# A change to a kernel

A Trainium2 kernel in raw Bass. Each change is traced through the code before it is run; then its result is given, and at the end why.

## The inputs

From the reference program:

~~~python
D_MODEL = 1024
BATCH = 1
SEQ = 256
DEPTH = 2
RET_HEAD_DIM = 128
RET_WIDTH = D_MODEL // 2
RET_HEADS = RET_WIDTH // RET_HEAD_DIM
HGRN_HEAD_DIM = 128
HGRN_WIDTH = D_MODEL - RET_WIDTH
HGRN_HEADS = HGRN_WIDTH // HGRN_HEAD_DIM
MIX_WIDTH = RET_WIDTH + HGRN_WIDTH
IN_WIDTHS = [RET_WIDTH] * 4 + [HGRN_WIDTH] * 5
IN_COLS = sum(IN_WIDTHS)
RET_CHUNK = 128
HGRN_CHUNK = 64
ROPE_BASE = 10000.0
N_EXPERTS = 16
CAPACITY_FACTOR = 2
EXPERT_FF = 1024
NORM_EPS = 1e-6
GRID_W = 64
CTX_LEN = 256
N_MIXERS = 2
N_POOL_GROUPS = 4
POOL_WINDOWS = (2, 4, 8, 16)
POOL_GROUP_DIM = D_MODEL // N_POOL_GROUPS
HEAD_DIM = 128
N_Q_HEADS = D_MODEL // HEAD_DIM
N_KV_HEADS = 2
Q_PER_KV = N_Q_HEADS // N_KV_HEADS
QKV_DIM = (N_Q_HEADS + 2 * N_KV_HEADS) * HEAD_DIM
ROPE_THETA = 10000.0
Q_BLOCK = 128
D_FF = 4 * D_MODEL
N_MOD = 6
EPS = 1e-6
N_POOL_LAYERS = (DEPTH + 1) // 2
N_ATTN_LAYERS = DEPTH // 2
_drawn_inputs = setup_inputs
def setup_inputs(seed=0):
    out = dict(first_inputs(seed))
    for name, value in second_inputs(seed + 1).items():
        if name != "x":
            out[name + "_2"] = value
    return out
def setup_inputs(seed=0):
    import zlib
    import numpy as np
    out = dict(_drawn_inputs(seed))
    spreads = {}
    factors = {'ret_norm_g': 3.622,
     'hgrn_norm_g': 3.33,
     'lower_bounds': 7.72,
     'norm2_g': 2.814,
     'final_norm_g': 2.946,
     'g_mix_pre_2': 3.313,
     'g_mlp_post_2': 2.847,
     'g_q_2': 8.0,
     'g_k_2': 8.0,
     'g_mix_post_2': 5.041,
     'pool_scale_2': 2.768}
    for name, (base, spread) in spreads.items():
        noise = np.random.default_rng([zlib.crc32(name.encode()), seed]).standard_normal(out[name].shape)
        drawn = base * np.exp(spread * noise) if base else spread * noise
        out[name] = __import__('jax').numpy.asarray(drawn.astype(out[name].dtype))
    for name, factor in factors.items():
        out[name] = (out[name] * factor).astype(out[name].dtype)
    return out
~~~

## The kernel

This version passes the check below. Parts that the changes do not touch are left out, as marked.

~~~python
import itertools
from contextlib import ExitStack
import numpy as np
import concourse.bass as bass
from concourse import mybir
ALU = mybir.AluOpType
ACT = mybir.ActivationFunctionType
F32 = mybir.dt.float32
F32R = mybir.dt.float32r
BF16 = mybir.dt.bfloat16
U8 = mybir.dt.uint8
U32 = mybir.dt.uint32
AX = mybir.AxisListType
P = 128
D = 1024
KC = D // P
S = 256
NT = S // P
DEPTH = 2
# ... lines 20 to 22 left out
NEXP = 16
# ... lines 24 to 26 left out
NMOD = 6
NQ, NKV = 8, 2
EPS = 1e-6
HEAD_SCALE = float(P) ** -0.5
# ... lines 31 to 57 left out
GROUP = 4
NGROUP = NEXP // GROUP
# ... lines 60 to 68 left out
def build_program(nc, x, cols, w_in, w_out, w_router, w_gate, w_up, w_down, final_g, ctx_x, w_ada,
# ... lines 70 to 85 left out
    mods = place("mods", [P, DEPTH, NMOD * KC, 2])
    mod_gain = place("mod_gain", [P, DEPTH, 2, 2, KC])
    cT = place("silu_c", [P, KC, 32])
    ones = place("ones", [P, P])
    lb = place("lower_bound", [P, 3, DEPTH, H4])
    eps = place("eps", [P, 1])
    ssq = place("ssq", [P, 4])
    std = place("std", [P, 4])
    rinv = place("rinv", [P, 4])
# ... lines 95 to 165 left out
    x4 = place("x4", [P, NT, D])
    assert at[0] == first_at
    ys = place("y2", [P, NT, D])
    xs2 = place("xs2", [P, 2 * NT, D])
    xT2 = place("xT2", [P, KC, S])
# ... lines 171 to 176 left out
    dg = place("diag", [P, KC, P])
    rows = place("gate_rows", [P, 3, D])
# ... lines 179 to 217 left out
    def S_(name):
        if name not in sems:
            sems[name] = es.enter_context(nc.semaphore(name))
        return sems[name]
# ... lines 222 to 231 left out
    ident = K("ident")
# ... lines 233 to 267 left out
    def wait_landed(pe, name):
        slot, _, value = items[name]
        pe.wait_ge(landed[slot], value)
# ... lines 271 to 275 left out
    filled, frees, where_is, read_by = [0] * 8, [0] * 8, {}, {}
    def take(pe, name, bank, readers=1):
        if frees[bank]:
            pe.wait_ge(bank_free[bank], frees[bank])
        frees[bank] += readers
        read_by[name] = (bank_free[bank], frees[bank])
        where_is[name] = (bank, None, None)
        return psum[bank]
    def fill(ins, name):
        bank = where_is[name][0]
        filled[bank] += 1
        where_is[name] = (bank, bank_full[bank], filled[bank])
        ins.then_inc(bank_full[bank], 1)
# ... lines 289 to 291 left out
    def full(eng, name):
        bank, sem, value = where_is[name]
        eng.wait_ge(sem, value)
        return psum[bank]
    def freed(eng, name):
        eng.wait_ge(*read_by[name])
    def free(ins, name):
        ins.then_inc(bank_free[where_is[name][0]], 1)
# ... lines 300 to 302 left out
        slot, part = split_item(l, j)[0], slice(half * SLOT // 2, (half + 1) * SLOT // 2)
        return (ring[:, slot, part], w_high[:, (SPLITS * l + j) % 2, part],
                w_low[:, slot, part])
    class InTurn:
# ... lines 307 to 316 left out
        def then_inc(self, sem, n, value=None):
            self.ins.then_inc(sem, n)
            self.totals[id(sem)] = self.totals.get(id(sem), 0) + n
            self.mine = (sem, value or self.totals[id(sem)])
        def tick(self, _=None):
            self.then_inc(self.step, 1)
        def free(self, _, name):
            self.then_inc(read_by[name][0], 1, read_by[name][1])
# ... lines 325 to 329 left out
        part = slice(2 * b, 2 * b + 2)
# ... lines 331 to 336 left out
    def view(x, m, first, step, wide=True):
# ... lines 338 to 349 left out
    def _(pe):
        mm, turn = nc.tensor.matmul, nc.tensor.transpose
        turned = [None]
        def transposes(tag, src, ready, first=4):
            for t in range(NT):
                ready(t)
                for b in range(4):
                    bank = (first + b) % 8
                    ps = take(pe, (tag, b), bank) if t == 0 else psum[bank]
                    for c in (2 * b, 2 * b + 1):
                        at_ = (c % 2) * S + t * P
                        ins = turn(ps[:, at_:at_ + P], src(t)[:, c * P:(c + 1) * P], ident)
                    if t == NT - 1:
                        fill(ins, (tag, b))
            turned[0] = tag
        def wait_turned(c=KC - 1):
            freed(pe, (turned[0], c // 2))
        def rows_ready(name):
            seen = [0]
            def ready(t):
# ... lines 370 to 372 left out
        xs_ready, xs2_ready = rows_ready("xs_ready"), rows_ready("xs2_ready")
# ... lines 374 to 398 left out
        for l in range(DEPTH):
# ... lines 400 to 627 left out
            def turn_gates(g, half):
# ... lines 629 to 632 left out
                for k in range(2):
                    first = (GROUP - 2 * half - k) % GROUP
# ... lines 635 to 838 left out
            for e in range(NEXP):
                g, i = divmod(e, GROUP)
                gate_and_up(e)
                for part in range(2):
# ... lines 843 to 846 left out
                    elif i == 2 and g + 1 < NGROUP:
# ... lines 848 to 853 left out
                    late_ada(n)
                if e == max(LATE_AFTER) + 1:
                    late_columns(ADA_LATE[-1])
# ... lines 857 to 873 stand in the diff
            first = [items[("mlp", l, n)][0] for n in range(4)]
            base_h, base_o = hid_done[l], out_done[l]
            def parts(n, c):
                return [w.rearrange("p (c n) -> p c n", c=c)
                        for w in (w_high[:, n % 2, :], w_low[:, first[n], :])]
            pe.wait_ge(S_("x_split"), l + 1)
            pe.wait_ge(S_("x_split_by_pool"), l + 1)
            with pe.Fori(0, 4) as i:
                for b in range(2):
                    pe.wait_ge(S_("w_split"), 16 * i + (64 * l + 4 * b + 4))
                    wh, wl = parts(b, KC)
                    for j in range(4):
                        k = 4 * b + j
                        pe.wait_ge(S_("relu_ready"), i * 8 + (base_h + k + 1))
                        for c in range(KC):
                            part = slice(j * P, (j + 1) * P)
                            ins = product(psum[k % 2][:, 0:T], (wh[:, c, part], wl[:, c, part]),
                                          (x_high[:, c, 0:T], x_low[:, c, 0:T]), c == 0,
                                          c == KC - 1)
                        if j < 3:
                            ins.then_inc(S_("hidden_full"), 1)
                        else:
                            ins.then_inc(weights_used, 1)
                for b in range(2):
                    pe.wait_ge(S_("w_split"), 16 * i + (64 * l + 4 * b + 12))
                    wh, wl = parts(2 + b, 4)
                    pe.wait_ge(S_("hidden_ready"), i * 8 + (base_h + 2 + 4 * (b + 1)))
                    for t in range(tiles):
                        for half in range(2):
                            k = (b * tiles + t) * 2 + half
                            pe.wait_ge(S_("out_added"), i * (4 * tiles) + (base_o + k + 5))
                            for c in range(4):
                                row = slice(t * P, (t + 1) * P)
                                part = slice(half * 512, (half + 1) * 512)
                                ins = product(psum[2 + k % 4][:, :],
                                              (h_high[:, b, c, row], h_low[:, b, c, row]),
                                              (wh[:, c, part], wl[:, c, part]), c == 0, c == 3)
                            if (t, half) == (tiles - 1, 1):
# ... lines 912 to 918 stand in the diff
        for c in range(KC):
            name = ("pool_d", c // 2)
            ps = take(pe, name, 4 + c // 2) if c % 2 == 0 else ps
            for t in range(NT):
                ins = mm(ps[:, (c % 2) * S:(c % 2 + 1) * S],
                         xs2[:, t, c * P:(c + 1) * P], band[:, c // 2, t, :],
                         start=t == 0, stop=t == NT - 1)
            if c % 2:
                fill(ins, name)
        pe.wait_ge(S_("pool_w_ready"), 1)
        w = ring[:, items[("mix2", 0, 0)][0], 0:2048].rearrange("p (g k e) -> p g k e", g=4, k=2)
        for b in range(4):
            freed(pe, ("pool_d", b))
# ... lines 932 to 938 stand in the diff
                                 diffT[:, 2 * g + k, t * P:(t + 1) * P], w[:, g, k, :],
                                 start=k == 0, stop=k == 1)
                if (t, half) == (NT - 1, 1):
# ... lines 942 to 948 stand in the diff
        mlp(0)
        def project(t, n, name, bank, it, last):
            w = wait_landed(pe, it).rearrange("p (c n) -> p c n", c=KC)
            ps = take(pe, name, bank)
            for c in range(KC):
                ins = mm(ps[:, :], xT2[:, c, t * P:(t + 1) * P], w[:, c, :], start=c == 0,
                         stop=c == KC - 1)
            if last:
                fill_and_release(ins, name, it)
# ... lines 958 to 971 stand in the diff
            name = ("qT", pair)
            ps = take(pe, name, pair)
            for head in (2 * pair, 2 * pair + 1):
                for t in range(NT):
                    at_ = (head % 2) * S + t * P
                    ins = turn(ps[:, at_:at_ + P], qr[:, t, head * P:(head + 1) * P], ident)
            fill(ins, name)
        pe.wait_ge(S_("k_rot_ready"), NT)
        ps = take(pe, "kT", 4)
        for g in range(NKV):
            for t in range(NT):
                at_ = g * S + t * P
                ins = turn(ps[:, at_:at_ + P], kv[:, t, 0, g * P:(g + 1) * P], ident)
        fill(ins, "kT")
# ... lines 986 to 995 left out
        def turn_probs(u):
            name = ("pT", u)
            pe.wait_ge(S_("prob_ready"), u + 1)
            ps = take(pe, name, 2 + u % 2)
            for j in range(4):
                ins = turn(ps[:, j * P:(j + 1) * P], pr[:, u % 2, j * P:(j + 1) * P], ident)
            fill(ins, name)
        def values(head):
# ... lines 1004 to 1006 left out
            ps = take(pe, name, 4 + head % 2)
            g = head // 4
            for j in range(4):
                left = (kv[:, j, 1, g * P:(g + 1) * P] if j < NT
                        else cv[:, j - NT, g * P:(g + 1) * P])
                ins = mm(ps[:, 0:S], left, prT[:, j, :], start=j == 0, stop=j == 3)
# ... lines 1013 to 1018 stand in the diff
            if u and u % 2 == 0:
# ... lines 1020 to 1042 stand in the diff
        mlp(1)
    @block.scalar
    def _(act):
        turn = InTurn(act, "act_step")
        raw = nc.scalar.activation
        f, step, free = turn(raw), turn.tick, turn.free
# ... lines 1049 to 1052 left out
        def norm_stats(tiles, ready, src, junk, width=D, first=0):
            for t in range(tiles):
                ready(t)
                step(f(junk(t), src(t), ACT.Square, accum_out=ssq[:, first + t:first + t + 1]))
            cols_ = slice(first, first + tiles)
            f(std[:, cols_], ssq[:, cols_], ACT.Sqrt, bias=eps[:, :],
              scale=1.0 / width).then_inc(S_("std_ready"), 1)
        def odd_chunks(tag, out, gain, shift=None):
            for b in (1, 3):
                ps = full(act, (tag, b))
                for c in (2 * b, 2 * b + 1):
                    kw = {} if shift is None else {"bias": shift(c)}
                    at_ = (c % 2) * S
                    ins = f(out(c), ps[:, at_:at_ + S], ACT.Identity, scale=gain(c), **kw)
                    if c % 2 == 0:
                        step(ins)
                free(ins, (tag, b))
# ... lines 1070 to 1081 left out
        def high_item(l, j):
            slot, _, value = split_item(l, j)
# ... lines 1084 to 1086 left out
            act.wait_ge(landed[slot], value)
            for half in range(2):
                whole, high, _ = split_half(l, j, half)
                f(high, whole, ACT.Copy).then_inc(S_("mix_high_ready"), 1)
# ... lines 1091 to 1101 left out
        def x_tile_ready(l):
            def ready(t):
# ... lines 1104 to 1109 left out
        for l in range(DEPTH):
# ... lines 1111 to 1120 left out
            for d, kind in enumerate((HFF, HFB)):
# ... lines 1122 to 1133 left out
                for head in range(H4):
                    step(f(hf[:, 1 - d, head, :], hf[:, 1 - d, head, :], ACT.Identity,
                           scale=lb[:, 1, l, head:head + 1], bias=lb[:, 0, l, head:head + 1]))
                    ins = f(hk[:, d, head, :], hk[:, d, head, :], ACT.Identity,
                            scale=lb[:, 2, l, head:head + 1])
# ... lines 1139 to 1161 left out
            for n, kind in enumerate(mixer_items()):
# ... lines 1163 to 1182 left out
                if kind == HG:
                    high_item(l, OUT_1)
                    for t in range(NT):
                        name = ("ret_o", l, t)
                        ps = full(act, name)
                        f(sq[:, t, :], ps[:, :], ACT.Square).then_inc(S_("ret_sq_ready"), 1)
                    for t in range(NT):
                        name = ("hgrn_o", l, t)
                        ps = full(act, name)
                        step(f(xs[:, t, W4:D], ps[:, :], ACT.Square,
                               accum_out=ssq[:, t:t + 1]))
                    f(std[:, 0:NT], ssq[:, 0:NT], ACT.Sqrt, bias=eps[:, :],
                      scale=1.0 / W4).then_inc(S_("std_ready"), 1)
                    expect("ret_sum_ready")
                    f(rstat[:, 1, :, :], rstat[:, 0, :, :], ACT.Sqrt, bias=eps[:, :],
                      scale=1.0 / P).then_inc(S_("ret_std_ready"), 1)
# ... lines 1199 to 1216 left out
            for t in range(NT):
                ins = f(logit[:, t, :], ps[:, t * NEXP:(t + 1) * NEXP], ACT.Exp,
                        bias=rstats[:, t, 1:2], accum_out=rstats[:, t, 2:3])
# ... lines 1220 to 1223 left out
            def ctx_stats(src):
                for t in range(NT):
                    step(f(cxn[:, t, :], src[:, t, :], ACT.Square,
                           accum_out=ssq[:, 2 + t:3 + t]))
                f(std[:, 2:4], ssq[:, 2:4], ACT.Sqrt, bias=eps[:, :],
                  scale=1.0 / D).then_inc(S_("std_ready"), 1)
# ... lines 1230 to 1238 left out
            def ctx_step(e):
# ... lines 1240 to 1273 left out
                elif (l, e) == (1, 14):
# ... lines 1275 to 1281 left out
                    f(ckst[:, 1, :], ckst[:, 0, :], ACT.Sqrt, bias=eps[:, :],
                      scale=1.0 / P).then_inc(S_("ctx_k_std_ready"), 1)
            for e in range(NEXP):
# ... lines 1285 to 1299 left out
                if i == GROUP - 1:
                    name = ("py", l, g, 0)
                    ps = full(act, name)
                    free(f(Y[:, 0:512], ps[:, :], ACT.Copy), name)
                for n in LATE_AFTER.get(e, ()):
                    ada_row(n)
        for t in range(NT):
            norm_stats(1, lambda _: x_tile_ready(DEPTH)(t), lambda _: h[:, t, :],
                       lambda _: xs2[:, t, :], first=t)
        def row_of(tag, i, row):
            for half in range(2):
                name = (tag, i, half)
                ps = full(act, name)
                free(f(rows[:, row, half * 512:(half + 1) * 512], ps[:, :], ACT.Copy), name)
        def next_rows(t):
            expect("x4_ready")
        def pre_norm(first, tiles=NT):
            norm_stats(tiles, next_rows, lambda t: x4[:, first + t, :],
                       lambda t: xs2[:, first + t, :], first=first)
# ... lines 1319 to 1328 stand in the diff
            if 0 in quarters:
                act.wait_ge(landed[slot], per_item * (i + shift) + value)
                act.wait_ge(weights_used, used or 4 * (i + shift) + (number - 1))
            for q in quarters:
                raw(w_high[:, n % 2, quarter(q)], ring[:, slot, quarter(q)],
                    ACT.Copy).then_inc(S_("w_high_ready"), 1)
        def first_high(l):
            mlp_high(l, 0, 0, range(4), items[("mix2", l, 0)][1])
        def mlp(l):
            T, base_h, base_i = S, hid_done[l], mlp_base[l]
            def relus(i, b, units):
                for j in units:
                    if j < 3:
                        act.wait_ge(S_("hidden_full"), 6 * i + (24 * l + 3 * b + j + 1))
                    else:
                        act.wait_ge(weights_used, 4 * i + (base_i + b + 1))
                    act.wait_ge(S_("hidden_ready"), 8 * i + (base_h + 4 * b + j + 1))
                    raw(h_raw[:, j % 2, 0:T], psum[(4 * b + j) % 2][:, 0:T],
                        ACT.Relu).then_inc(S_("relu_ready"), 1)
            def blocks(i, last):
                for n in range(4):
                    plan = hidden_plan if n < 2 else output_plan
                    for unit in range(4):
                        if not (last and n == 3):
                            mlp_high(l, i, n + 1, plan.get(unit, ()))
                        if n < 2:
                            relus(i, n, (unit,))
            with act.Fori(0, 3) as i:
                blocks(i, False)
            blocks(3, True)
            turn.mine = None
        def high_modulated(tag, l):
            for b in (1, 3):
                ps = full(act, (tag, b))
                for c in (2 * b, 2 * b + 1):
                    at_ = (c % 2) * S
                    step(f(x_full[:, c, :], ps[:, at_:at_ + S], ACT.Identity,
                           scale=mod_gain[:, l, 1, 0, c:c + 1],
                           bias=mods[:, l, 3 * KC + c, 0:1]))
                part = slice(2 * b, 2 * b + 2)
# ... lines 1369 to 1392 stand in the diff
                ps = full(act, name)
# ... lines 1394 to 1404 stand in the diff
            free(f(xs2[:, t, 0:2 * P], ps[:, 0:2 * P], ACT.Square), name)
            expect("k_sum2_ready")
            heads = slice(t * NKV, (t + 1) * NKV)
            f(kst[:, 1, heads], kst[:, 0, heads], ACT.Sqrt, bias=eps[:, :],
              scale=1.0 / P).then_inc(S_("k_std_ready"), 1)
        for pair in range(4):
            name = ("qT", pair)
            ps = full(act, name)
            free(f(qT2[:, 2 * pair:2 * pair + 2, :], ps[:, :].rearrange("p (a t) -> p a t", a=2),
                   ACT.Copy), name)
        def exponentials(u):
# ... lines 1416 to 1418 left out
            free(f(pr[:, u % 2, :], ps[:, :], ACT.Exp, bias=soft[:, u % 4, 1:2],
                   scale=HEAD_SCALE, accum_out=soft[:, u % 4, 2:3]), name)
        exponentials(0)
# ... lines 1422 to 1442 stand in the diff
            post_norm(t, 1)
    @block.vector
    def _(dve):
        turn = InTurn(dve, "dve_step")
        tick, step, free = turn.tick, turn.tick, turn.free
        v = nc.vector
        tt, ts, stt = turn(v.tensor_tensor), turn(v.tensor_scalar), turn(v.scalar_tensor_tensor)
        copy, reciprocal, reduce = turn(v.tensor_copy), turn(v.reciprocal), turn(v.tensor_reduce)
        memset, top8, top8_at = turn(v.memset), turn(v.max), turn(v.max_index)
        replace, copy_where = turn(v.match_replace), turn(v.copy_predicated)
# ... lines 1453 to 1456 left out
        def normalise(tiles, src, out, signal, first=0):
            expect("std_ready")
            step(reciprocal(rinv[:, first:first + tiles], std[:, first:first + tiles]))
# ... lines 1460 to 1466 left out
        def even_chunks(tag, out, gain, shift=None):
            for b in (0, 2):
                ps = full(dve, (tag, b))
                for c in (2 * b, 2 * b + 1):
                    at_ = (c % 2) * S
                    if shift is None:
                        ins = ts(out(c), ps[:, at_:at_ + S], gain(c), None, ALU.mult)
                    else:
                        ins = ts(out(c), ps[:, at_:at_ + S], gain(c), shift(c), ALU.mult,
                                 ALU.add)
                    if c % 2 == 0:
                        tick(ins)
                free(ins, (tag, b))
        def split_chunks(tag, gain, after=lambda b: None):
# ... lines 1481 to 1518 left out
        for l in range(DEPTH):
# ... lines 1520 to 1537 left out
            for i, kind in enumerate((RQ, RK)):
                for t in range(NT):
# ... lines 1540 to 1542 left out
                    halves = ps[:, :].rearrange("p (h b d) -> p h b d", h=H4, b=2)
# ... lines 1544 to 1552 left out
                    tt(rot[:, i, t, :], rope_t[:, 0, :], rope_t[:, 1, :],
                       ALU.add).then_inc(S_("rot_ready"), 1)
# ... lines 1555 to 1557 left out
            tt(hx[:, 0, :, :], hk[:, 0, :, :], hk[:, 1, :, :],
               ALU.add).then_inc(S_("k_sum_ready"), 1)
# ... lines 1560 to 1576 left out
            def widen(lv):
                m = WIDTHS[lv]
                after, before = hx[:, 0, :, :], hx[:, 1, :, :]
# ... lines 1580 to 1601 left out
            def ada_bias(n):
                name = ("ada_c", l, n)
                ps = full(dve, name)
                bias = C("b_ada", NMOD * KC * l + 4 * n, 4)
# ... lines 1606 to 1751 left out
            def ctx_normalise():
                normalise(NT, lambda t: cx[:, t, :], lambda t: cxn[:, t, :], "ctx_rows_ready",
                          first=2)
# ... lines 1755 to 1758 left out
            def ctx_add(i):
# ... lines 1760 to 1763 left out
                for t in range(NT):
                    tick(stt(cy[:, t, :], cy[:, t, :], rinv[:, 2 + t:3 + t], crow[:, :],
                             ALU.mult, ALU.mult))
                    tt(cx[:, t, :], cx[:, t, :], cy[:, t, :],
                       ALU.add).then_inc(S_("ctx_x_ready"), 1)
            def ctx_step(e):
# ... lines 1770 to 1778 left out
                elif (l, e) == (1, 14):
                    for t in range(NT):
                        freed(dve, ("ckv", t))
                    reduce(ckst[:, 0, :], cksq[:, :, :].rearrange("p t (h d) -> p (t h) d", h=NKV),
                           AX.X, ALU.add).then_inc(S_("ctx_k_sum_ready"), 1)
# ... lines 1784 to 1796 left out
            def ctx_middle(e):
# ... lines 1798 to 1808 left out
                elif what in range(0, 16, 2):
                    for b in range(2):
# ... lines 1811 to 1813 left out
                        some = chid[:, 2 * b:2 * b + 2, :]
# ... lines 1815 to 1828 left out
            for e in range(NEXP):
# ... lines 1830 to 1835 left out
                for part in range(2):
                    if i == 0 and g:
                        add_sums(g - 1, part)
                    elif i == 2 and g + 1 < NGROUP:
                        gathered(g + 1, part)
                if i == GROUP - 1:
                    name = ("py", l, g, 1)
                    ps = full(dve, name)
                    free(copy(Y[:, 512:D], ps[:, :]), name)
# ... lines 1845 to 1847 left out
            for t in range(NT):
                add_sums(NGROUP - 1, t)
        dve.wait_ge(S_("final_g_landed"), 16)
        for t in range(NT):
            expect("std_ready")
            step(reciprocal(rinv[:, t:t + 1], std[:, t:t + 1]))
            stt(x4[:, t, :], h[:, t, :], rinv[:, t:t + 1], gfin[:, :], ALU.mult,
                ALU.mult).then_inc(S_("x4_ready"), 1)
# ... lines 1856 to 1874 stand in the diff
                for c in (2 * b, 2 * b + 1):
                    at_ = (c % 2) * S
                    ins = ts(x_full[:, c, :], ps[:, at_:at_ + S],
                             mod_gain[:, l, 1, 0, c:c + 1], mods[:, l, 3 * KC + c, 0:1],
                             ALU.mult, ALU.add)
                    if c % 2 == 0:
                        tick(ins)
                free(ins, (tag, b))
                part = slice(2 * b, 2 * b + 2)
                tick(copy(x_high[:, part, :], x_full[:, part, :]))
                ins = tt(x_low[:, part, :], x_full[:, part, :], x_high[:, part, :].bitcast(F32),
                         ALU.subtract)
                if b == 0:
                    tick(ins)
            ins.then_inc(S_("x_split"), 1)
        def mlp_low(l, i, n, quarters):
            slot = items[("mlp", l, n % 4)][0]
            for q in quarters:
                dve.wait_ge(S_("w_high_ready"), 16 * i + (64 * l + 4 * n + q + 1))
                nc.vector.tensor_tensor(w_low[:, slot, quarter(q)], ring[:, slot, quarter(q)],
                                        w_high[:, n % 2, quarter(q)].bitcast(F32),
# ... lines 1896 to 1902 stand in the diff
            def squares(i, b, units):
                if 0 in units:
                    dve.wait_ge(weights_used, 4 * i + (base_i - 1 + b))
                for j in units:
# ... lines 1907 to 1909 left out
                    vector.tensor_tensor(q, q, q, ALU.mult).then_inc(S_("squared"), 1)
                    dve.wait_ge(S_("squared"), 8 * i + (k + 1))
                    vector.tensor_copy(h_high[:, b, j, 0:T], q).then_inc(S_("squared_high"), 1)
                    dve.wait_ge(S_("squared_high"), 8 * i + (k + 1))
# ... lines 1914 to 1922 stand in the diff
                        else:
                            dve.wait_ge(S_("out_full"), (4 * tiles - 2) * i
                                        + (4 * 6 * l + k - b + 1))
                        dve.wait_ge(S_("out_added"), 4 * tiles * i + (base_o + 9 + k - 2 * tiles))
                        part = slice(half * 512, (half + 1) * 512)
                        vector.tensor_tensor(ys[:, t, part], ys[:, t, part],
                                             psum[2 + k % 4][:, :],
                                             ALU.add).then_inc(S_("out_added"), 1)
            def blocks(i, last):
                for n in range(4):
                    plan = hidden_plan if n < 2 else output_plan
                    for unit in range(4 if n < 2 else tiles):
# ... lines 1935 to 1938 left out
                        elif not (last and n == 3):
                            sums(i, n - 2, (unit,))
            with dve.Fori(0, 3) as i:
# ... lines 1942 to 1975 stand in the diff
        for i in range(2):
            g = gqk[:, i, :]
            g4 = g.rearrange("p (a b d) -> p a b d", a=2, b=2)
            tick(tt(rope_g[:, i, 0, :, :], rope_c[:, 0, :, :],
                    g.unsqueeze(1).broadcast_to([P, NT, P]), ALU.mult))
            for t in range(NT):
                sin4 = rope_c[:, 1, t, :].rearrange("p (a b d) -> p a b d", a=2, b=2)
                out4 = rope_g[:, i, 1, t, :].rearrange("p (a b d) -> p a b d", a=2, b=2)
                for b in range(2):
                    tick(tt(out4[:, :, b, :], sin4[:, :, b, :], g4[:, :, 1 - b, :], ALU.mult))
        def rotate(x, t, heads, i, tmp, out):
# ... lines 1987 to 1990 left out
            tick(tt(tmp[0].rearrange("p (h d) -> p h d", h=heads),
                    x.rearrange("p (h d) -> p h d", h=heads), cos_, ALU.mult))
            for b in range(2):
                for a in range(2):
                    tick(tt(tmp4[:, a::2, b, :], quarters[:, a::2, 1 - b, :],
                                sin4[:, a, b, :].unsqueeze(1).broadcast_to([P, heads, 32]),
# ... lines 1997 to 2002 stand in the diff
            reduce(qst[:, 0, heads], q_sq[:, t, :].rearrange("p (h d) -> p h d", h=NQ), AX.X,
                   ALU.add).then_inc(S_("q_sum_ready"), 1)
            expect("q_std_ready")
            step(reciprocal(qst[:, 2, heads], qst[:, 1, heads]))
            rows_ = q_raw[:, t, :].rearrange("p (h d) -> p h d", h=NQ)
            step(tt(rows_, rows_, qst[:, 2, heads].unsqueeze(2).broadcast_to([P, NQ, P]),
# ... lines 2009 to 2015 stand in the diff
                   AX.X, ALU.add).then_inc(S_("k_sum2_ready"), 1)
            expect("k_std_ready")
            step(reciprocal(kst[:, 2, heads], kst[:, 1, heads]))
# ... lines 2019 to 2024 left out
        ps = full(dve, "kT")
        free(copy(kT2[:, :, 0:S], ps[:, :].rearrange("p (g s) -> p g s", g=NKV)), "kT")
        def score_max(u):
# ... lines 2028 to 2030 left out
            ts(soft[:, u % 4, 1:2], soft[:, u % 4, 0:1], -HEAD_SCALE, None,
# ... lines 2032 to 2038 left out
        for u in range(NQ * NT):
            freed(dve, ("s", u))
            step(reciprocal(soft[:, u % 4, 3:4], soft[:, u % 4, 2:3]))
            ts(pr[:, u % 2, :], pr[:, u % 2, :], soft[:, u % 4, 3:4], None,
               ALU.mult).then_inc(S_("prob_ready"), 1)
            if u + 2 < NQ * NT:
                score_max(u + 2)
            if u >= 2 and u % 2 == 0:
                take_values(u // 2 - 1)
# ... lines 2048 to 2063 stand in the diff
        turn = InTurn(pool, "pool_step")
        g.memset(ones[:, :], 1.0)
        g.memset(zeros[:, :], 0.0).then_inc(S_("gate_T_full"), 1)
        g.memset(eps[:, :], EPS).then_inc(S_("scattered"), 1)
        g.memset(cT[:, :, :], 0.0).then_inc(S_("ones_ready"), 1)
        for l in range(DEPTH):
# ... lines 2070 to 2107 left out
        g.dma_start(rows[:, 2, :], pool_scale.partition_broadcast(P)).then_inc(
# ... lines 2109 to 2113 left out
        tt = turn(g.tensor_tensor)
        def diagonal(l, which, s, post):
            at_ = (3 * which + 2) * KC
            tt(gate_col[:, :], mods[:, l, at_:at_ + KC, s], C(post, KC * l, KC), ALU.mult)
            turn.tick()
            tt(dg[:, :, :], ident.unsqueeze(1).broadcast_to([P, KC, P]),
               gate_col[:, :].unsqueeze(2).broadcast_to([P, KC, P]),
               ALU.mult).then_inc(S_("diag_ready"), 1)
        def split_odd_banks(tag):
            for b in (1, 3):
                freed(pool, (tag, b))
                part = slice(2 * b, 2 * b + 2)
                ins = tt(x_low[:, part, :], x_full[:, part, :], x_high[:, part, :].bitcast(F32),
                         ALU.subtract)
                if b == 1:
                    turn.tick()
            ins.then_inc(S_("x_split_by_pool"), 1)
# ... lines 2131 to 2140 stand in the diff
        w = ring[:, slot, 0:2048].rearrange("p (g k e) -> p g k e", g=4, k=2)
        scale = rows[:, 2, :].rearrange("p (g e) -> p g e", g=4)
        for k in range(2):
            ins = tt(w[:, :, k, :], w[:, :, k, :], scale, ALU.mult)
# ... lines 2145 to 2150 stand in the diff
        clear_sums(NT, X4_BEFORE["mlp0"])
        pool.wait_ge(S_("q_rot_ready"), NT)
        pool.wait_ge(S_("k_rot_ready"), NT)
        diagonal(1, 0, 0, "g_mix_post")
        full(pool, ("rows_mix1", 0, 1))
        diagonal(1, 1, 0, "g_mlp_post")
# ... lines 2157 to 2159 left out
    def _(sp):
# ... lines 2161 to 2240 left out
        for t in range(NT):
            sp.wait_ge(S_("x4_ready"), X4_TOTAL - NT + t + 1)
            sp.dma_start(out[t * P:(t + 1) * P, :], x4[:, t, :]).then_inc(S_("stored"), 16)
# ... lines 2244 to 2250 left out
    half = P // 2
# ... lines 2252 to 2320 left out
~~~

## The check

Each version is built for the chip and then run in the instruction-level simulator with its race detector on. The run must end, and the outputs must be finite and agree with the reference within bounds. A version can fail by a data race, a semaphore race, a deadlock, NaN or inf, wrong values, a read of memory that it has not written, or a refusal by the build. The simulator fills memory that was never written with NaN and refuses most reads of bytes that still belong to an earlier tile.

## Change 1, to the kernel above

~~~diff
--- before.py
+++ after.py
@@ -857,17 +857,16 @@
                 ctx_after(e)
             for t in range(NT):
                 scatter(NGROUP - 1, t)
-        def post_rows(tag, n):
-            for i in range(n):
-                pe.wait_ge(S_("diag_ready"), rows_done[0] + 1)
-                for half in range(2):
-                    name = (tag, i, half)
-                    ps = take(pe, name, 2 * (rows_done[0] % 2) + half)
-                    ins = mm(ps[:, :], ones[:, :],
-                             dg[:, 4 * half:4 * half + 4, :].rearrange("p a b -> p (a b)"),
-                             start=True, stop=True)
-                    fill(ins, name)
-                rows_done[0] += 1
+        def post_rows(tag, bank):
+            pe.wait_ge(S_("diag_ready"), rows_done[0] + 1)
+            for half in range(2):
+                name = (tag, 0, half)
+                ps = take(pe, name, bank + half)
+                ins = mm(ps[:, :], ones[:, :],
+                         dg[:, 4 * half:4 * half + 4, :].rearrange("p a b -> p (a b)"),
+                         start=True, stop=True)
+                fill(ins, name)
+            rows_done[0] += 1
         rows_done = [0]
         def mlp(l):
             T, tiles = S, NT
@@ -912,7 +911,7 @@
                                 ins.then_inc(weights_used, 1)
                             else:
                                 ins.then_inc(S_("out_full"), 1)
-        post_rows("rows_mix0", 1)
+        post_rows("rows_mix0", 0)
         pe.wait_ge(S_("bands_landed"), 16)
         for t in range(NT):
             xs2_ready(t)
@@ -932,7 +931,7 @@
         for t in range(NT):
             for half in range(2):
                 name = ("pool_y", t, half)
-                ps = take(pe, name, 2 * (t % 2) + half)
+                ps = take(pe, name, 2 * (t % 2) + half, readers=2)
                 for g in (2 * half, 2 * half + 1):
                     for k in range(2):
                         ins = mm(ps[:, (g % 2) * S:(g % 2 + 1) * S],
@@ -942,7 +941,7 @@
                     fill_and_release(ins, name, ("mix2", 0, 0))
                 else:
                     fill(ins, name)
-        post_rows("rows_mlp0", 1)
+        post_rows("rows_mlp0", 2)
         transposes("xm0", lambda t: xs2[:, t, :], xs2_ready, first=4)
         for b in range(8):
             pe.wait_ge(bank_free[b], frees[b])
@@ -958,14 +957,24 @@
             else:
                 fill(ins, name)
         pe.wait_ge(S_("relu_ready"), hid_done[1] + 2)
-        transposes("xa", lambda t: xs2[:, t, :], xs2_ready, first=6)
+        def turn_tile(t):
+            xs2_ready(t)
+            for b in range(2):
+                name = ("xa", t, b)
+                ps = take(pe, name, (6, 0)[t] + b)
+                for c in range(4):
+                    part = slice((4 * b + c) * P, (4 * b + c + 1) * P)
+                    ins = turn(ps[:, c * P:(c + 1) * P], xs2[:, t, part], ident)
+                fill(ins, name)
+        turn_tile(0)
         pe.wait_ge(S_("out_added"), out_done[1] + 8)
-        for b in range(4):
-            wait_turned(2 * b)
         for t in range(NT):
+            for b in range(2):
+                freed(pe, ("xa", t, b))
             for n in range(2):
                 project(t, n, ("q", n, t), 2 + 2 * n + t, ("mix2", 1, n), t == NT - 1)
-        for t in range(NT):
+            if t == 0:
+                turn_tile(1)
             project(t, 2, ("kv", t), 6 + t, ("mix2", 1, 2), t == NT - 1)
         pe.wait_ge(S_("q_rot_ready"), NT)
         for pair in range(4):
@@ -1013,6 +1022,7 @@
             fill(ins, name)
         scores(0)
         scores(1)
+        post_rows("rows_mix1", 4)
         for u in range(NQ * NT):
             if u + 2 < NQ * NT:
                 scores(u + 2)
@@ -1020,23 +1030,25 @@
                 values(u // 2 - 1)
             turn_probs(u)
         values(NQ - 1)
-        post_rows("rows_mix1", 1)
-        post_rows("rows_mlp1", 1)
-        freed(pe, ("o", NQ - 2))
-        freed(pe, ("o", NQ - 1))
+        freed(pe, ("o", NQ - 4))
+        freed(pe, ("o", NQ - 3))
         for t in range(NT):
             for n in range(2):
                 it = ("mix2", 1, 3 + n)
                 w = wait_landed(pe, it).rearrange("p (c n) -> p c n", c=KC)
                 name = ("wo", n, t)
-                ps = take(pe, name, 4 + 2 * n + t)
+                ps = take(pe, name, 6 - 2 * t + n, readers=2)
                 for c in range(KC):
+                    if c >= NQ - 2:
+                        freed(pe, ("o", c))
                     ins = mm(ps[:, :], oT[:, c, t * P:(t + 1) * P], w[:, c, :], start=c == 0,
                              stop=c == KC - 1)
                 if t == NT - 1:
                     fill_and_release(ins, name, it)
                 else:
                     fill(ins, name)
+            if t == 0:
+                post_rows("rows_mlp1", 2)
         transposes("xm1", lambda t: xs2[:, t, :], xs2_ready, first=0)
         for b in range(8):
             pe.wait_ge(bank_free[b], frees[b])
@@ -1319,10 +1331,26 @@
         def post_norm(first, tiles=NT, ready=lambda t: expect("ys_ready")):
             norm_stats(tiles, ready, lambda t: ys[:, first + t, :],
                        lambda t: xs2[:, first + t, :], first=first)
-        def odd_modulated(tag, l, which):
-            odd_chunks(tag, lambda c: xT2[:, c, :],
-                       lambda c: mod_gain[:, l, which, 0, c:c + 1],
-                       lambda c: mods[:, l, 3 * which * KC + c, 0:1])
+        def bank_stats(t, names):
+            for half, name in enumerate(names):
+                ps = full(act, name)
+                cell = (2 + t, t)[half]
+                free(f(xs2[:, t, half * 512:(half + 1) * 512], ps[:, :], ACT.Square,
+                       accum_out=ssq[:, cell:cell + 1]), name)
+                if half == 0:
+                    step(f(std[:, cell:cell + 1], ssq[:, cell:cell + 1], ACT.Identity,
+                           bias=eps[:, :], scale=1.0 / D))
+            f(std[:, t:t + 1], ssq[:, t:t + 1], ACT.Sqrt, bias=std[:, 2 + t:3 + t],
+              scale=1.0 / D).then_inc(S_("std_ready"), 1)
+        def odd_modulated(t):
+            name = ("xa", t, 1)
+            ps = full(act, name)
+            for c in range(4):
+                ins = f(xT2[:, 4 + c, t * P:(t + 1) * P], ps[:, c * P:(c + 1) * P], ACT.Identity,
+                        scale=mod_gain[:, 1, 0, 0, 4 + c:5 + c], bias=mods[:, 1, 4 + c, 0:1])
+                if c < 3:
+                    step(ins)
+            free(ins, name)
         def mlp_high(l, i, n, quarters, used=None):
             slot, number, value = items[("mlp", l, n % 4)]
             shift = n // 4
@@ -1369,24 +1397,21 @@
                 free(f(x_high[:, part, :], x_full[:, part, :], ACT.Copy), (tag, b))
         for t in range(NT):
             pre_norm(t, 1)
+        row_of("rows_mix0", 0, 0)
+        first_high(0)
         odd_chunks("pool_d", lambda c: diffT[:, c, :], lambda c: mod_gain[:, 0, 0, 0, c:c + 1])
-        row_of("rows_mix0", 0, 0)
         for t in range(NT):
-            for half in range(2):
-                name = ("pool_y", t, half)
-                ps = full(act, name)
-                free(f(ys[:, t, half * 512:(half + 1) * 512], ps[:, :], ACT.Copy), name)
-            post_norm(t, 1, ready=lambda t: None)
-        first_high(0)
-        row_of("rows_mlp0", 0, 1)
+            bank_stats(t, [("pool_y", t, half) for half in range(2)])
         for t in range(NT):
             pre_norm(t, 1)
+        row_of("rows_mlp0", 0, 1)
         high_modulated("xm0", 0)
         mlp(0)
-        for t in range(NT):
-            post_norm(t, 1)
-            pre_norm(t, 1)
-        odd_modulated("xa", 1, 0)
+        post_norm(0, 1)
+        pre_norm(0, 1)
+        post_norm(1, 1)
+        odd_modulated(0)
+        pre_norm(1, 1)
         for t in range(NT):
             for n in range(2):
                 name = ("q", n, t)
@@ -1394,11 +1419,12 @@
                 part = slice(n * 512, (n + 1) * 512)
                 step(f(q_raw[:, t, part], ps[:, :], ACT.Copy))
                 free(f(q_sq[:, t, part], ps[:, :], ACT.Square), name)
+            if t == 0:
+                odd_modulated(1)
             expect("q_sum_ready")
             heads = slice(t * NQ, (t + 1) * NQ)
             f(qst[:, 1, heads], qst[:, 0, heads], ACT.Sqrt, bias=eps[:, :],
               scale=1.0 / P).then_inc(S_("q_std_ready"), 1)
-        for t in range(NT):
             name = ("kv", t)
             ps = full(act, name)
             step(f(kv[:, t, :, :], ps[:, :].rearrange("p (a b) -> p a b", a=2), ACT.Copy))
@@ -1422,21 +1448,19 @@
         for u in range(NQ * NT):
             if u + 1 < NQ * NT:
                 exponentials(u + 1)
+            if u == 0:
+                row_of("rows_mix1", 0, 0)
             name = ("pT", u)
             ps = full(act, name)
             t = u % NT
             free(f(prT[:, :, t * P:(t + 1) * P], ps[:, :].rearrange("p (a t) -> p a t", a=4),
                    ACT.Copy), name)
         first_high(1)
-        row_of("rows_mix1", 0, 0)
-        row_of("rows_mlp1", 0, 1)
         for t in range(NT):
-            for n in range(2):
-                name = ("wo", n, t)
-                ps = full(act, name)
-                free(f(ys[:, t, n * 512:(n + 1) * 512], ps[:, :], ACT.Copy), name)
-            post_norm(t, 1, ready=lambda t: None)
+            bank_stats(t, [("wo", n, t) for n in range(2)])
             pre_norm(t, 1)
+            if t == 0:
+                row_of("rows_mlp1", 0, 1)
         high_modulated("xm1", 1)
         mlp(1)
         for t in range(NT):
@@ -1856,19 +1880,31 @@
         def normalise_x4(first, tiles=NT):
             normalise(tiles, lambda t: x4[:, first + t, :], lambda t: xs2[:, first + t, :],
                       "xs2_ready", first=first)
-        def even_modulated(tag, l, which):
-            even_chunks(tag, lambda c: xT2[:, c, :],
-                        lambda c: mod_gain[:, l, which, 0, c:c + 1],
-                        lambda c: mods[:, l, 3 * which * KC + c, 0:1])
-        def add_branch(tag, i, row, first, tiles=NT):
-            freed(dve, (tag, i, 0))
-            freed(dve, (tag, i, 1))
+        def even_modulated(t):
+            name = ("xa", t, 0)
+            ps = full(dve, name)
+            for c in range(4):
+                ins = ts(xT2[:, c, t * P:(t + 1) * P], ps[:, c * P:(c + 1) * P],
+                         mod_gain[:, 1, 0, 0, c:c + 1], mods[:, 1, c, 0:1], ALU.mult, ALU.add)
+                if c < 3:
+                    tick(ins)
+            free(ins, name)
+        def add_scaled(t, branch):
             expect("std_ready")
-            step(reciprocal(rinv[:, first:first + tiles], std[:, first:first + tiles]))
-            for t in range(first, first + tiles):
-                tick(stt(ys[:, t, :], ys[:, t, :], rinv[:, t:t + 1], rows[:, row, :],
-                         ALU.mult, ALU.mult))
-                tt(x4[:, t, :], x4[:, t, :], ys[:, t, :], ALU.add).then_inc(S_("x4_ready"), 1)
+            step(reciprocal(rinv[:, t:t + 1], std[:, t:t + 1]))
+            stt(x4[:, t, :], branch, rinv[:, t:t + 1], x4[:, t, :], ALU.mult,
+                ALU.add).then_inc(S_("x4_ready"), 1)
+        def gate_banks(t, names, tag):
+            for half, name in enumerate(names):
+                freed(dve, (tag, 0, half))
+                ps = full(dve, name)
+                part = slice(half * 512, (half + 1) * 512)
+                free(tt(ys[:, t, part], ps[:, :], rows[:, 0, part], ALU.mult), name)
+        gated_sum = rows[:, 2, :]
+        def gate_sum(t, tag):
+            for half in range(2):
+                freed(dve, (tag, 0, half))
+            tick(tt(gated_sum, ys[:, t, :], rows[:, 1, :], ALU.mult))
         def split_modulated(tag, l):
             for b in (0, 2):
                 ps = full(dve, (tag, b))
@@ -1896,7 +1932,7 @@
                                         ALU.subtract).then_inc(S_("w_split"), 1)
         def first_low(l):
             mlp_low(l, 0, 0, range(4))
-        def mlp(l, after):
+        def mlp(l, tag):
             T, tiles = S, NT
             base_h, base_o, base_i = hid_done[l], out_done[l], mlp_base[l]
             vector = nc.vector
@@ -1914,9 +1950,9 @@
                     vector.tensor_tensor(h_low[:, b, j, 0:T], q,
                                          h_high[:, b, j, 0:T].bitcast(F32),
                                          ALU.subtract).then_inc(S_("hidden_ready"), 1)
-            def sums(i, b, some):
+            def sums(i, b, some, halves=(0, 1)):
                 for t in some:
-                    for half in range(2):
+                    for half in halves:
                         k = (b * tiles + t) * 2 + half
                         if (t, half) == (tiles - 1, 1):
                             dve.wait_ge(weights_used, 4 * i + (base_i + 3 + b))
@@ -1942,34 +1978,37 @@
                 blocks(i, False)
             blocks(3, True)
             turn.mine = None
-            for t in range(tiles):
-                sums(3, 1, (t,))
+            def summed(t):
                 dve.wait_ge(S_("out_added"), base_o + 8 + 16 * tiles - 2 * (tiles - 1 - t))
                 memset(soft[:, 0, 3:4], 0.0).then_inc(S_("ys_ready"), 1)
-                after(t)
+            sums(3, 1, (0,))
+            summed(0)
+            gate_sum(0, tag)
+            sums(3, 1, (1,), (0,))
+            add_scaled(0, gated_sum)
+            sums(3, 1, (1,), (1,))
+            summed(1)
         for t in range(NT):
             normalise_x4(t, 1)
+        first_low(0)
         even_chunks("pool_d", lambda c: diffT[:, c, :], lambda c: mod_gain[:, 0, 0, 0, c:c + 1])
         for t in range(NT):
-            add_branch("rows_mix0", 0, 0, t, 1)
+            gate_banks(t, [("pool_y", t, half) for half in range(2)], "rows_mix0")
+            add_scaled(t, ys[:, t, :])
         for t in range(NT):
             normalise_x4(t, 1)
         step(memset(soft[:, :, :], 0.0))
         memset(soft[:, 3, 3:4], 0.0).then_inc(S_("relu_ready"), 2)
         memset(soft[:, 3, 3:4], 0.0).then_inc(S_("hidden_ready"), 2)
         memset(soft[:, 3, 3:4], 0.0).then_inc(S_("out_added"), 8)
-        first_low(0)
         split_modulated("xm0", 0)
         dve.wait_ge(S_("ys_cleared"), 1)
-        def next_layer(t):
-            if t:
-                add_branch("rows_mlp0", 0, 1, t - 1, 1)
-                normalise_x4(t - 1, 1)
-            if t == NT - 1:
-                add_branch("rows_mlp0", 0, 1, t, 1)
-                normalise_x4(t, 1)
-                even_modulated("xa", 1, 0)
-        mlp(0, next_layer)
+        mlp(0, "rows_mlp0")
+        normalise_x4(0, 1)
+        even_modulated(0)
+        gate_sum(1, "rows_mlp0")
+        add_scaled(1, gated_sum)
+        normalise_x4(1, 1)
         dve.wait_ge(S_("rope2_landed"), 16)
         dve.wait_ge(S_("gqk_landed"), 16)
         full(dve, ("rows_mlp0", 0, 1))
@@ -1997,6 +2036,8 @@
                                 ALU.mult))
             return tt(out, tmp[0], tmp[1], ALU.add)
         for t in range(NT):
+            if t == 0:
+                even_modulated(1)
             for n in range(2):
                 freed(dve, ("q", n, t))
             heads = slice(t * NQ, (t + 1) * NQ)
@@ -2009,7 +2050,6 @@
                     ALU.mult))
             rotate(q_raw[:, t, :], t, NQ, 0, (q_tmp[:, 0, :], q_tmp[:, 1, :]),
                    qr[:, t, :]).then_inc(S_("q_rot_ready"), 1)
-        for t in range(NT):
             freed(dve, ("kv", t))
             heads = slice(t * NKV, (t + 1) * NKV)
             reduce(kst[:, 0, heads], xs2[:, t, 0:2 * P].rearrange("p (h d) -> p h d", h=NKV),
@@ -2048,16 +2088,14 @@
         take_values(NQ - 1)
         first_low(1)
         for t in range(NT):
-            add_branch("rows_mix1", 0, 0, t, 1)
+            gate_banks(t, [("wo", n, t) for n in range(2)], "rows_mix1")
+            add_scaled(t, ys[:, t, :])
             normalise_x4(t, 1)
         split_modulated("xm1", 1)
         dve.wait_ge(S_("ys_cleared"), 2)
-        def tile_by_tile(t):
-            if t:
-                add_branch("rows_mlp1", 0, 1, t - 1, 1)
-            if t == NT - 1:
-                add_branch("rows_mlp1", 0, 1, t, 1)
-        mlp(1, tile_by_tile)
+        mlp(1, "rows_mlp1")
+        gate_sum(1, "rows_mlp1")
+        add_scaled(1, gated_sum)
     @block.gpsimd
     def _(pool):
         g = nc.gpsimd
@@ -2131,10 +2169,6 @@
         def clear_sums(tiles, added):
             pool.wait_ge(S_("x4_ready"), added)
             turn(g.memset)(ys[:, 0:tiles, :], 0.0).then_inc(S_("ys_cleared"), 1)
-        for t in range(NT):
-            for half in range(2):
-                freed(pool, ("sum", DEPTH - 1, NGROUP - 1, t, half))
-        diagonal(0, 0, 0, "g_mix_post")
         pool.wait_ge(S_("pool_scale_landed"), 16)
         slot, _, value = items[("mix2", 0, 0)]
         pool.wait_ge(landed[slot], value)
@@ -2145,6 +2179,10 @@
             if k == 0:
                 turn.tick()
         ins.then_inc(S_("pool_w_ready"), 1)
+        for t in range(NT):
+            for half in range(2):
+                freed(pool, ("sum", DEPTH - 1, NGROUP - 1, t, half))
+        diagonal(0, 0, 0, "g_mix_post")
         full(pool, ("rows_mix0", 0, 1))
         diagonal(0, 1, 0, "g_mlp_post")
         split_odd_banks("xm0")
~~~

### Trace

1. Hunks in order.
- PE `post_rows(tag, bank)`: explicit bank, one pass.
- `rows_mix0` in banks 0,1; `pool_y` in banks 0..3 with `readers=2`; `rows_mlp0` in banks 2,3.
- Layer-1 pre-norm transposes become `turn_tile`, tile 0 in banks 6,7 and tile 1 in banks 0,1; the kv projections interleave with q.
- `rows_mix1` moves to banks 4,5 before the attention loop. `wo` goes to banks 6,7 then 4,5 with two readers; `rows_mlp1` goes to banks 2,3 between them.
- Scalar: `bank_stats` uses `ssq`/`std` cells t and 2+t; `odd_modulated(t)`; `first_high(0)` and `row_of` move; q and kv share one loop.
- Vector: `even_modulated(t)`, `add_scaled`, `gate_banks`, `gate_sum` into `rows[:, 2, :]`, split last `sums`, `first_low(0)` earlier.
- Pool: weight scaling comes before the first `diagonal`.

2. `post_rows` counts. `rows_done` is 0,1,2,3 at the four calls, so the waits on `diag_ready` are 1..4 and pool issues four diagonals. Is `dg` rewritten too soon? `diagonal(0, 1)` follows `full(pool, ("rows_mix0", 0, 1))` and `diagonal(1, 1)` follows `full(pool, ("rows_mix1", 0, 1))`. Matmuls finish in program order, so half 1 covers half 0.

3. Two readers of one bank. `take` adds 2 to `frees`, and `read_by` holds that total. `InTurn.free` makes the total its next wait, so ScalarE's `step(f(std...))` after half 0 also waits for VectorE's free of half 0. Does this lock? Both engines read half 0, then half 1, in that order. VectorE's tile 1 comes after `add_scaled(0)`, which needs the Sqrt of `bank_stats(0)`; that Sqrt needs only both half-1 frees. No cycle, and the next `take` waits for both.

4. Does anything order ScalarE's `Square` of `pool_y` against VectorE's `tt(ys[:, t, part], ps[:, :], ...)`? Both wait only for the same `full`, so they may overlap in one bank. The Trainium skill's PSUM page says that two different engines reading one bank and quadrant together collide on hardware. Both accesses are reads, so neither changes bytes. `take` already had `readers=1` as a parameter, but its other uses are left out. Whether the check counts two reads as a conflict is not settled by the lines; this stays an open risk, and it recurs for `wo`.

5. Arithmetic of `bank_stats`. Half 0 gives `std[2+t] = ssq/D + eps`; half 1 gives `ssq[t]`; Sqrt takes scale 1/D and bias `std[2+t]`. This is the full mean square plus eps. Each op waits on its predecessor through `free` or `step`. `gate_banks` forms y·row and `add_scaled` forms branch·rinv + x4: the same product as before.

6. Layer-0 order. ScalarE: row, `first_high(0)`, odd chunks, stats 0, stats 1, pre 0, pre 1. VectorE's `std_ready` uses: add 0, add 1, normalise 0, normalise 1. They match. `pre_norm(0)` overwrites `std[0]` only after `x4_ready`, which follows the reciprocal's read. The junk write to `xs2` follows `full` of `pool_y`, after PE's `pool_d` reads.

7. `first_high(0)` moved. It waits for `landed` and for `weights_used` at the number of `("mix2", 0, 0)`. Could this need `pool_y`'s release? The default `number - 1` guards an item two back, so numbers count preceding items and the mix2 number does not include mix2 itself. VectorE's `first_low(0)` waits only on `w_high_ready`. The placement of `w_high` and `w_low` is left out.

8. Pool move. Scaling touches the ring slot and `rows[:, 2, :]`, both behind landed waits. The moved `freed(sum)` waits still precede the first `dg` write. The later overwrite of `rows[:, 2, :]` by `gated_sum` follows `pool_w_ready`, PE's `pool_y`, and VectorE's `full`.

9. MLP tail. `summed(0)` waits `base_o + 8 + 32 - 2`, that is base+38. Preceding adds: 3·8 in the loop plus 6, plus the seed 8, gives 38. The first split call does k=6, the second k=7; `summed(1)` waits base+40. `gate_sum(0)` follows the `ys_ready` memset through `mine`. `add_scaled(0)` waits for ScalarE's `post_norm(0)`, which needs only the first `ys_ready`.

10. After mlp 0, ScalarE does post 0, pre 0, post 1, odd 0, pre 1. VectorE consumes add 0, normalise 0, add 1, normalise 1, with `even_modulated(0)` after normalise 0. The four std signals pair. `gate_sum(1)` overwrites the scratch row after `add_scaled(0)` completed, by `mine`.

11. `turn_tile`. Tile 0 waits for one `xs2_ready` and writes 4·128 fp32 columns, one bank, for each b. Banks 0,1 were last read by relus: `relu_ready` at `hid_done[1] + 2` covers them. Banks 2..5 wait for `out_added` +8. Project t=0 uses banks 2,4, kv 0 bank 6; t=1 uses 3,5 and 7; each tile's projections follow `freed` of its `xa` banks. Gain and shift indices with which=0 agree with the old lambdas.

12. Can ScalarE's q writes reach a buffer before tile 1's branch is done? `pre_norm(1)` waits for `x4_ready` of `add_scaled(1)` before the q loop, so `ys` and `rows` reads are over. `odd_modulated(1)` sits before `expect("q_sum_ready")`, and VectorE's `even_modulated(1)` before its q reduce: no cycle. The kv 0 square into `xs2[:, 0]` follows `full` of kv 0, issued by PE after both tile transposes.

13. Attention. `post_rows("rows_mix1", 4)` needs `kT` freed and pool's diagonal, which waits for rotations already finished. ScalarE drains it at u=0, after `exponentials(1)`, whose scores PE issued first. `values(0)` then gets bank 4.

14. `wo`. Heads 4 and 5 are awaited up front, which through bank reuse covers 0..3; `c >= 6` waits for heads 6 and 7. `rows_mlp1` needs banks 2,3 from pT. ScalarE reads it after `pre_norm(0)`, which needs no later PE work. The transposes in banks 0..3 then wait for it.

15. Totals: two `x4_ready` per stage are kept, so `X4_BEFORE` and the final store counts hold. `clear_sums` follows `add_scaled`, the last reader of `ys`.

16. Weighing. No missing order with a write was found, and every wait has its increment. The riskiest new access is the pair of unordered reads of `pool_y` and `wo` banks; their release is closed by `readers=2` in each `take`, but their overlap is not. Hidden aliasing of `w_high` is second. A pass is expected, with a data race (bank conflict) the main alternative.

Verdict before the run: it passes the check (chance of passing: 70 in 100).

### Result

The version failed with a data race.

~~~text
PsumBankConflict: PSUM bank conflict (core 0): DVE READ(bank0) and the earlier Activation READ(bank0) both use PSUM bank 0, partitions 0-31, and nothing orders them: the earlier instruction is Activation instruction #382 and engine DVE is only synchronized with Activation instructions through #381.
Prior Instruction I-8295 : ACT Activation wait:S[bank_free7]>=62 out=[dt.float32@xs2_120_set:[[4096, 128], [1, 512]], dt.float32@ssq_58_set+2:[[4, 128], [1, 1]]] in=[dt.float32@bank0_set:[[512, 128], [1, 512]], 0, 1, 0] func=ActivationFunctionType.Square  update:S[bank_free0]++1
Current Instruction I-10520 : DVE TensorTensor wait:S[bank_free6]>=73 out=[dt.float32@y2_119_set:[[2048, 128], [1, 512]]] in=[dt.float32@bank0_set:[[512, 128], [1, 512]], dt.float32@gate_rows_129_set:[[3072, 128], [1, 512]]] op=AluOpType.mult  update:S[bank_free0]++1
~~~

## Trying a fix

Step 4 left exactly this open, and step 16 named it as the riskiest access: Activation #382 is the `Square` of `pool_y` half 0 in bank 0, and DVE, synchronized only through #381, reads that bank in `gate_banks`. `wo` has the same pair. `gate_banks` must await the scalar read.

~~~diff
--- before.py
+++ after.py
@@ -1899,4 +1899,6 @@
                 freed(dve, (tag, 0, half))
                 ps = full(dve, name)
+                sem, count = read_by[name]
+                dve.wait_ge(sem, count - 1)
                 part = slice(half * 512, (half + 1) * 512)
                 free(tt(ys[:, t, part], ps[:, :], rows[:, 0, part], ALU.mult), name)
~~~

Each bank's total includes two readers, so total minus one, awaited before the vector engine's own increment, can only mean that the scalar read is done. This orders both `pool_y` and `wo`. ScalarE's next operation waits for the full total, which VectorE supplies after its read, so no cycle forms and no count changes. The remaining risk is a later fault that the first message hid, in the interleaved projections, the split tail or left-out aliasing. Chance of passing: 77 in 100.

The patched version passed the check.

The pass confirms that one wait in `gate_banks` orders both reads of the `pool_y` and `wo` banks; the patched version was not run on a chip. It cures the fault. Given up is the overlap of the two engines' reads of one half. The patch leaves ScalarE's next operation waiting for the full total, so the engines take turns; ScalarE could wait for its own increment alone.

## Why change 1 failed

The Trainium skill's PSUM page gives the rule: two engines on one bank and quadrant must be ordered, reads against reads included. On a chip, overlapping reads raise `PSUM_COLLISION` and mostly return wrong data. In the passing kernel ScalarE alone read `pool_y` and `wo` and copied them to `ys`; VectorE then worked from SBUF.

The trace in hindsight. Step 4 stood at the fault and did not decide it. It cited the collision rule and then wrote "Both accesses are reads, so neither changes bytes". That makes the pair look mild, whereas the page it cited says that colliding readers mostly get wrong data. The check counts the bank conflict as a data race, and the printed code shows both engines passing the same `full` with no wait between them.

Step 4's remark that `take` already had `readers=1` and that other uses are left out proves nothing about two engines on one bank.

Step 3 followed the frees correctly, but they order half 0 before ScalarE's next operation and order the next `take`, never the two reads of one half.

Step 16 put a pass first because no missing order "with a write" was found. That is the wrong criterion for PSUM. Its second risk, aliasing of `w_high`, did not stop the patched version, which keeps that order and passes. The 38 in step 9 and the bank numbers in steps 11 and 14 hold.

To carry over. When a change lets two engines access one PSUM bank and quadrant, reads included, look for an order between the two accesses themselves, by a direct wait or through a chain of waits. A shared `full` and a reader count for the next `take` order neither read against the other.
